# A change to a kernel

A Trainium2 kernel in raw Bass. Each change is traced through the code before it is run; then its result is given, and at the end why.

## The inputs

From the reference program:

~~~python
D_MODEL = 1024
BATCH = 1
SEQ = 512
DEPTH = 2
DEC_BATCH = 8
DEC_SEQ = 8
PAST_LEN = 4096
PAGE_SIZE = 128
EXPAND = 2
D_MIX = EXPAND * D_MODEL
HEAD_DIM = 64
H_A = D_MIX // (2 * HEAD_DIM)
H_B = D_MIX // (2 * HEAD_DIM)
H_KV_B = 2
R_B = H_B // H_KV_B
A_PATTERNS = ((128, 1), (512, 4), (2048, 16))
A_WINDOW = 2048
CMP_BLOCK = 32
CMP_HIDDEN = 128
SLC_BLOCK = 64
SLC_TOPN = 16
SLC_QBLOCK = 64
WIN_B = 512
WIN_QBLOCK = 128
C_DK = 128
C_DV = 128
H_C = D_MIX // C_DK
C_CHUNK = 64
N_EVEN = (DEPTH + 1) // 2
N_ODD = DEPTH // 2
ALPHA = (2 * DEPTH) ** 0.25
BETA = (8 * DEPTH) ** -0.25
SCALE = HEAD_DIM ** -0.5
LN_EPS = 1e-5
RMS_EPS = 1e-6
NEG = -1e30
FORCE = 1e4
AB_SIZES = (H_A * HEAD_DIM,) * 4 + (H_B * HEAD_DIM,) + (H_KV_B * HEAD_DIM,) * 6 + (H_B * HEAD_DIM, 3 * H_B)
AB_COLS = sum(AB_SIZES)
AB_OFFSETS = tuple(int(o) for o in np.cumsum(AB_SIZES)[:-1])
AB_VALUE_SLOTS = (2, 6, 8, 10)
kernel_name = 'hybrid_dilated_nsa_hgrn2_step'
~~~

The reference program's inputs, by name, type and shape:

~~~text
x_prompt: float32 [1, 512, 1024]
x_sample: float32 [8, 8, 1024]
cache_a_k: float32 [1, 8, 2048, 16, 64]
cache_a_v: float32 [1, 8, 2048, 16, 64]
cache_b_cmp_k: float32 [1, 320, 128, 2, 64]
cache_b_cmp_v: float32 [1, 320, 128, 2, 64]
cache_b_slc_k: float32 [1, 320, 128, 2, 64]
cache_b_slc_v: float32 [1, 320, 128, 2, 64]
cache_b_win_k: float32 [1, 8, 512, 2, 64]
cache_b_win_v: float32 [1, 8, 512, 2, 64]
state_c: float32 [1, 8, 16, 128, 128]
page_table: int32 [8, 32]
w_in_ab: float32 [1, 1024, 6960]
w_out_ab: float32 [1, 2048, 1024]
cmp_pe_k: float32 [1, 32, 64]
cmp_w1_k: float32 [1, 2048, 128]
cmp_w2_k: float32 [1, 128, 64]
cmp_pe_v: float32 [1, 32, 64]
cmp_w1_v: float32 [1, 2048, 128]
cmp_w2_v: float32 [1, 128, 64]
w_in_c: float32 [1, 1024, 8192]
c_norm_g: float32 [1, 2048]
w_out_c: float32 [1, 2048, 1024]
lb_param: float32 [2, 2048]
ln_g: float32 [2, 1024]
ln_b: float32 [2, 1024]
~~~

## The kernel

This version passes the check below. Parts that the changes do not touch are left out, as marked.

~~~python
from contextlib import ExitStack
import numpy as np
import concourse.bass as bass
from concourse import mybir
ALU = mybir.AluOpType
ACT = mybir.ActivationFunctionType
AX_X = mybir.AxisListType.X
F32 = mybir.dt.float32
I32 = mybir.dt.int32
U32 = mybir.dt.uint32
P = 128
D_MODEL = 1024
KD = D_MODEL // P
SEQ = 512
NB = 8
NT = 8
TS = NB * NT
TOK = SEQ + TS
TILES = SEQ // P
HD = 64
HA = 16
HB = 16
# ... lines 23 to 28 left out
CB = 32
# ... lines 30 to 43 left out
KC, VC, KS, VS, KW, VW = 5120, 5248, 5376, 5504, 5632, 5760
GB, GL, AB_COLS = 5888, 6912, 6960
# ... lines 46 to 53 left out
    kept, last = None, None
# ... lines 55 to 62 left out
        Space.last = self
# ... lines 64 to 67 left out
    def sb(self, name, shape, dt=F32):
        return self.stack.enter_context(self.nc.sbuf_tensor(f"{self.tag}_{name}", shape, dt))
    def bank(self, name, shape=(P, 512)):
# ... lines 71 to 76 left out
def turn_tokens(nc, rows, xT, ident, ident_in, page_loads, page_rows, ahead):
    with Space(nc, "t0") as s:
        x = s.sb("x", [P, TILES + 1, D_MODEL])
        turned = [s.bank(f"turned{b}", (P, 4, P)) for b in range(4)]
        x_ready = [s.sem(f"x_ready{m}") for m in range(TILES + 1)]
        turn_done, copied, ident_ready, pages_ready = (s.sem(n) for n in ("turn_done", "copied", "ident_ready", "pages_ready"))
        with nc.Block() as block:
# ... lines 84 to 108 left out
            def _(dve):
# ... lines 110 to 118 left out
                nc.vector.tensor_scalar(idx[:, :], pages[:, :], float(per), rest[:, 0:1], ALU.mult, ALU.add).then_inc(copied, 1)
                dve.wait_ge(copied, 2 * len(rows) + 1)
AB_UNITS = ([("b", KC, 408, 0, 0), ("b", KC + 408, 360, 0, 1)] + [("k", KA + 512 * i, 512, 0, i) for i in range(2)]
# ... lines 122 to 126 left out
    kind, c0, n, which, i = unit
    if kind in "qg" and which == 1:
# ... lines 129 to 133 left out
def project_ab(nc, xT, main, main_in, w_in, z, qT, gT, kv, kv_b, sgl, cmp_weights, pe_bias, pTc, vd, zs, ident, d, moved):
# ... lines 135 to 149 left out
        kind, c0, n, which, i = AB_UNITS[u]
        if kind in "qg" and which == 1:
# ... lines 152 to 167 left out
    with Space(nc, "pab") as s:
# ... lines 169 to 175 left out
        sc = gT[1][:, 0:2, :].rearrange("p a (b h n) -> p (a b) h n", b=2, h=HB)
# ... lines 177 to 180 left out
        same, diag = s.sb("same", [PBLK, P]), s.sb("diag", [P, HG])
# ... lines 182 to 184 left out
        turned, blocks_read, hid_done, h_ready, hid_read, m_done, kc_ready, vc_ready = (
            s.sem(n) for n in ("turned", "blocks_read", "hid_done", "h_ready", "hid_read", "m_done", "kc_ready", "vc_ready"))
        s_done, v_done, exp_in, exp_out, gate_ready, p_ready, t_done, line_sem = (
            s.sem(n) for n in ("s_done", "v_done", "exp_in", "exp_out", "gate_ready", "p_ready", "t_done", "line"))
        other_in, slot_in = s.sem("other_in"), [s.sem(f"slot_in{u}") for u in range(2)]
        PRODUCTS, ACT_READS, DVE_READS, SUMS = 8, 3, 5, 4
        pe_done, act_read, dve_read, sums, tokens = (s.sem(n) for n in ("pe_done", "act_read", "dve_read", "sums", "tokens"))
# ... lines 192 to 195 left out
        with nc.Block() as block:
# ... lines 197 to 213 left out
            def _(pe):
# ... lines 215 to 257 left out
                def turn_weights():
                    pe.wait_ge(p_ready, 1)
                    for g in range(KVB):
# ... lines 261 to 263 left out
                        last.then_inc(t_done, 1)
# ... lines 265 to 333 left out
            def places(u):
                kind, c0, cols, which, i = AB_UNITS[u]
# ... lines 336 to 344 left out
            def _(act):
                def silu(u):
                    at = 64 * u + KVB * PBLK
                    act.wait_ge(hid_done, u + 1)
                    nc.scalar.copy(pe_bias[u][:, :], bC[2][:, at:at + 1]).then_inc(hid_read, 1)
                    act.wait_ge(hid_read, u + 1)
                    nc.scalar.activation(h[:, u, :], bC[2][:, 64 * u:at], ACT.Silu, bias=pe_bias[u][:, :]).then_inc(h_ready, 1)
                def gates(u):
                    kind, c0, cols, which, i = AB_UNITS[u]
# ... lines 354 to 357 left out
                for u in range(NU):
# ... lines 359 to 364 left out
                    nc.scalar.copy(zs[u % 2][:, 0:n], bZ[:, 0:n]).then_inc(act_read, 1)
                    if u == 11:
                        act.wait_ge(exp_in, 1)
                        nc.scalar.activation(sc[:, :, :, :], sc[:, :, :, :], ACT.Exp).then_inc(exp_out, 1)
# ... lines 369 to 385 left out
            def _(dve):
# ... lines 387 to 399 left out
                def after(u, i):
# ... lines 401 to 442 left out
                    if (u, i) == (11, 4):
                        nc.vector.tensor_tensor(scf, scf, denf.unsqueeze(2).broadcast_to(flat), ALU.mult).then_inc(p_ready, 1)
                    if (u, i) == (12, 3):
                        for g in range(KVB):
                            dve.wait_ge(t_done, g + 1)
# ... lines 448 to 452 left out
                for u in range(NU):
                    (C11, C12, C21, C22), part, scale = places(u)
                    p0, d0 = PRODUCTS * u, DVE_READS * u
                    def add(out, bank, more):
                        nc.vector.scalar_tensor_tensor(out=out, in0=part(bank), scalar=scale, in1=more, op0=ALU.mult, op1=ALU.add).then_inc(dve_read, 1)
# ... lines 458 to 526 left out
class Norm:
# ... lines 528 to 541 left out
    STEPS = 8
    def vector(self, dve, line, m, n, x, acc):
        nc = self.nc
        for half in range(2):
            c = slice(512 * half, 512 * half + 512)
            line(nc.vector.scalar_tensor_tensor(out=self.r[0:n, c], in0=x[0:n, c], scalar=ALPHA,
                                                in1=acc[half][0:n, :], op0=ALU.mult, op1=ALU.add))
            line(nc.vector.bn_stats(self.stats[0:n, half, :], self.r[0:n, c]))
        line(nc.vector.bn_aggr(self.mv[0:n, :], self.stats[0:n, :, :]))
        nc.vector.tensor_scalar(self.rstd[0:n, 0:1], self.mv[0:n, 1:2], LN_EPS, None, ALU.add).then_inc(self.var_ready, 1)
        dve.wait_ge(self.std_ready, m + 1)
        line(nc.vector.reciprocal(self.rstd[0:n, 0:1], self.rstd[0:n, 1:2]))
        line(nc.vector.tensor_scalar(self.r[0:n, :], self.r[0:n, :], self.mv[0:n, 0:1], self.rstd[0:n, 0:1],
                                     ALU.subtract, ALU.mult))
        line(nc.vector.tensor_tensor(self.r[0:n, :], self.r[0:n, :], self.gain[0:n, :], ALU.mult))
    def scalar(self, act, m, n):
        act.wait_ge(self.var_ready, m + 1)
        self.nc.scalar.activation(self.rstd[0:n, 1:2], self.rstd[0:n, 0:1], ACT.Sqrt).then_inc(self.std_ready, 1)
def attend_prompt(nc, qT, gT, kv, kv_b, sgl, pTc, vd, ident, bias_p, out, finish, ahead):
# ... lines 561 to 573 stand in the diff
        bO = [s.bank(f"bO{u}") for u in range(2)]
        bias_in = [s.sem(f"bias_in{u}") for u in range(2)]
        t_done, t_read = ([s.sem(f"{n}{h}") for h in range(2)] for n in ("t_done", "t_read"))
        s_done, s_read, exp_done, den_ready, p_ready, key_ready, pv_done, o_read = (
# ... lines 578 to 603 stand in the diff
                def store(grp):
                    sp.wait_ge(o_read, grp + 1)
                    sp.dma_start(out[grp], gT[grp // 8][:, grp % 8, :]).then_inc(stored, 16)
                for grp in range(16):
                    if grp >= 2:
                        sp.wait_ge(s_read, 8 * (grp - 1 if grp - 2 < 8 else 8 + 2 * (grp - 9)))
                    sp.dma_start(bias[grp % 2][:, :, :], bias_p[grp]).then_inc(bias_in[grp % 2], 16)
                    if grp == 2:
# ... lines 612 to 618 stand in the diff
            @block.tensor
            def _(pe):
# ... lines 621 to 627 stand in the diff
                            pe.wait_ge(s_read, 2 * (i - 2) + h + 1)
# ... lines 629 to 684 stand in the diff
                            act.wait_ge(s_read, 2 * i + h + 1)
                            at = sc[i % RING][h][:, 0:cols]
                            nc.scalar.activation(at, at, ACT.Exp, bias=nmax[:, i % RING, h:h + 1], scale=-1.0,
                                                 accum_out=den[:, i % RING, h:h + 1]).then_inc(exp_done, 1)
                    ku = keys_step(i)
                    if ku is not None:
                        act.wait_ge(t_done[0], keys_place[ku] + 1)
                        if ku >= 2 and ku < 8:
                            act.wait_ge(s_done, 8 * (ku - 1))
# ... lines 694 to 740 stand in the diff
                for i in range(NJ):
                    u, m, cols = job(i)
                    kind, p, grp = UNITS[u]
                    pool.wait_ge(den_ready, i + 1)
                    for h in range(2):
                        at = sc[i % RING][h][:, 0:cols]
                        c = {"A": 0, "S": HB, "W": 2 * HB}[kind] + h * RB + p
                        gate = 1.0 if kind == "A" else sgl[:, m, c:c + 1]
                        nc.gpsimd.tensor_scalar(at, at, rden[:, i % RING, h:h + 1], gate, ALU.mult, ALU.mult).then_inc(p_ready, 1)
                finish(pool)
    def out_stored(sp):
        sp.wait_ge(stored, 16 * 16)
    return out_stored
def merge_ahead(h, w_rows, ahead):
    return ([(ahead[:, k * D_MODEL:(k + 1) * D_MODEL], w_rows[k * P:(k + 1) * P, :]) for k in range(MERGE_W)]
            + [(ahead[:, MERGE_W * D_MODEL + k * SEQ:MERGE_W * D_MODEL + (k + 1) * SEQ], h[k]) for k in range(MERGE_H)])
MERGE_W, MERGE_H = 3, 2
def merge(nc, h, z, o_a, o_cmp, o_slc, o_win, x_prompt, x_sample, w_out, ln_g, ln_b, x1, x1T, ident, arena, ahead_in, rows_stored, loads, next_weights, kept_rows, kept_in):
    n, rows = TS, slice(SEQ, TOK)
    with Space(nc, "mab") as s:
# ... lines 761 to 770 left out
        acc_s, turned = s.bank("acc_s"), [s.bank(f"turned{b}", (P, 4, P)) for b in range(3)]
# ... lines 772 to 777 left out
        ORDER = (0, 1, TILES, 2, 3)
        with nc.Block() as block:
            @block.sync
            def _(sp):
# ... lines 782 to 801 left out
                def keep_rows(i):
                    m = ORDER[i]
# ... lines 804 to 812 left out
            def _(act):
# ... lines 814 to 816 left out
                for b in range(4):
                    act.wait_ge(turn_done, b + 1)
                    nc.scalar.copy(hs[:, 4 * b:4 * b + 4, :], turned[b % 3][:, :, 0:n]).then_inc(turn_copied, 1)
                def turn_in(i):
                    m = ORDER[i]
                    k = P if m < TILES else n
                    for half in range(2):
                        f = 4 + 2 * i + half
                        act.wait_ge(turn_done, f + 1)
                        nc.scalar.copy(x1T[:, 4 * half:4 * half + 4, m * P:m * P + k], turned[f % 3][:, :, 0:k]).then_inc(turn_copied, 1)
# ... lines 827 to 829 left out
                nc.scalar.copy(y2[:, :], acc_s[n:P, :]).then_inc(y2_ready, 1)
# ... lines 831 to 838 left out
            def _(pool):
                pool.wait_ge(sig_ready, 2)
                Line(pool, pool_line)(nc.gpsimd.tensor_tensor(sig[:, 0, :], sig[:, 0, :], ins[:, 0, :], ALU.mult))
                nc.gpsimd.tensor_tensor(ins[:, 2, :], ins[:, 2, :], sig[:, 0, :], ALU.mult).then_inc(ha_ready, 1)
            @block.vector
            def _(dve):
# ... lines 845 to 852 left out
                nc.vector.tensor_tensor(ins[:, 1, :].rearrange("p (r g d) -> p g r d", g=KVB, d=HD),
                                        ins[:, 3, :].rearrange("p (g r d) -> p g r d", g=KVB, d=HD),
                                        sig[:, 1, :].rearrange("p (g r d) -> p g r d", g=KVB, d=HD), ALU.mult).then_inc(hb_ready, 1)
# ... lines 856 to 867 left out
            def _(pe):
                def place(f):
# ... lines 870 to 880 left out
                def turn(i):
                    m = ORDER[i]
                    k = P if m < TILES else n
                    pe.wait_ge(normed, i + 1)
                    for half in range(2):
                        bank = place(4 + 2 * i + half)
                        for j in range(4):
                            c = (4 * half + j) * P
                            last = nc.tensor.transpose(bank[:, j, 0:k], x1[0:k, m, c:c + P], ident[0:k, 0:k])
                        last.then_inc(turn_done, 1)
# ... lines 891 to 931 left out
def attend_sample_a(nc, z, cache_k, cache_v, o, on, ident, consts, arena, ring_in, new_in_ring, next_rows, idx, spare_in):
    NP, NF, NK, RING = HA // 2, 5, 10, 13
    KEYS = NK * P + NT
    QUAD = 4 * NT
    (kc, kl), (vc, vl) = cache_parts(cache_k), cache_parts(cache_v)
    with Space(nc, "sa") as s:
# ... lines 938 to 945 left out
        sc = [s.sb(f"sc{u}", [P, KEYS]) for u in range(2)]
        pT, pT_new = s.sb("pT", [P, NK, P]), s.sb("pT_new", [NT, P])
        bias, own = s.sb("bias", [P, KEYS]), s.sb("own", [P, 4, HD])
        nmax3, nmax, den, rden = s.sb("nmax3", [P, 3]), s.sb("nmax", [P, 1]), s.sb("den", [P, 1]), s.sb("rden", [P, 1])
        wide = s.sb("wide", [P, 4, HD])
        bT = [s.bank(f"bT{w}") for w in range(4)]
        bS = [s.bank(f"bS{i}") for i in range(3)]
        bO = s.bank("bO")
        slot_in = ring_in + [s.sem(f"slot_in{i}") for i in range(NF, RING)]
        new_in, copied = ([s.sem(f"{n}{u}") for u in range(2)] for n in ("new_in", "copied"))
        stored = [s.pool_dma_sem(f"stored{u}") for u in range(2)]
        bias_ready, zeroed, turned, scored, s_read, max_ready, exp_done = (
            s.sem(n) for n in ("bias_ready", "zeroed", "turned", "scored", "s_read", "max_ready", "exp_done"))
        den_ready, weighed, o_read, wide_ready, on_ready = (s.sem(n) for n in ("den_ready", "weighed", "o_read", "wide_ready", "on_ready"))
# ... lines 960 to 962 left out
        place = {part: at for at, part in enumerate(parts)}
# ... lines 964 to 975 left out
        with nc.Block() as block:
            @block.sync
            def _(sp):
                def load(at):
# ... lines 980 to 986 left out
                    if f < 4:
                        sp.dma_start(slot[:, :, :], big[b, :, 2 * f:2 * f + 2, :]).then_inc(slot_in[at % RING], 16)
                    else:
                        sp.dma_start(slot[:, :, :].rearrange("p r c -> p (r c)"), last[b, 96:128, 1, :, :]).then_inc(slot_in[at % RING], 16)
# ... lines 991 to 994 left out
                sp.dma_start(own[:, :, :].rearrange("p h d -> p (h d)"), consts["own_head"]).then_inc(bias_ready, 16)
# ... lines 996 to 1018 left out
            def _(pe):
# ... lines 1020 to 1023 left out
                def keys(b, f):
                    at = place[b, f]
                    pe.wait_ge(slot_in[at % RING], 16 * (at // RING) + 16)
# ... lines 1027 to 1034 left out
                def scores(b, f):
                    for e in range(2):
                        pe.wait_ge(copied[e], copies(key_fill(b, f, 3), e))
                    if b >= 1 and f % 2 == 0:
                        pe.wait_ge(s_read, 3 * (b - 1) + f // 2 + 1)
                    for half in range(2):
                        for c in range(4):
                            j, rows = 2 * c + half, slice(QUAD * c, QUAD * (c + 1))
                            last = nc.tensor.matmul(bS[f // 2][rows, 2 * P * (f % 2):2 * P * (f % 2 + 1)], q_own[:, b, j, :],
                                                    kT[(NF * b + f) % 3][:, j, :], start=(half == 0), stop=(half == 1))
                    if f == NF - 1:
                        for half in range(2):
                            for c in range(4):
                                j, rows = 2 * c + half, slice(QUAD * c, QUAD * (c + 1))
                                last = nc.tensor.matmul(bS[2][rows, 2 * P:2 * P + NT], q_own[:, b, j, :],
                                                        kT_new[:, j, b * NT:(b + 1) * NT], start=(half == 0), stop=(half == 1))
                    last.then_inc(scored, 1)
                def turn_weights(b):
                    pe.wait_ge(exp_done, b + 1)
# ... lines 1054 to 1060 left out
                def weigh(b):
                    for e in range(2):
                        pe.wait_ge(copied[e], copies(weight_fill(b, 2), e))
                    pe.wait_ge(new_in[b % 2], 16 * (b // 2) + 16)
                    if b >= 1:
                        pe.wait_ge(o_read, b)
                    for c in range(4):
                        rows, cols = slice(QUAD * c, QUAD * (c + 1)), slice(4 * HD * c, 4 * HD * (c + 1))
                        nc.tensor.matmul(bO[rows, 0:4 * HD], pT_new[:, rows], v_new[b % 2][:, cols], start=True, stop=False)
                    for f in range(NF):
                        at = place[b, NF + f]
                        pe.wait_ge(slot_in[at % RING], 16 * (at // RING) + 16)
                        for t in range(2):
                            for c in range(4):
                                rows, cols = slice(QUAD * c, QUAD * (c + 1)), slice(4 * HD * c, 4 * HD * (c + 1))
                                last = nc.tensor.matmul(bO[rows, 0:4 * HD], pT[:, 2 * f + t, rows], ring[at % RING][:, t, cols],
                                                        start=False, stop=(f == NF - 1 and t == 1))
                        last.then_inc(weighed, 1)
# ... lines 1079 to 1095 left out
            def copy_key(eng, copy, e, b, f):
                for i in range(4):
                    n = key_fill(b, f, i)
                    if n % 2 == e:
# ... lines 1100 to 1102 left out
                        copy(kT[(NF * b + f) % 3][:, 2 * i:2 * i + 2, :].rearrange("p j k -> p (j k)"), bT[n % 4][:, :]).then_inc(copied[e], 1)
# ... lines 1104 to 1116 left out
            def _(act):
                act.wait_ge(turned, 1)
                nc.scalar.copy(kT_new[:, :, :].rearrange("p j t -> p (j t)"), bT[0][:, :]).then_inc(copied[0], 1)
                for b in range(NB + 1):
                    for f in range(NF):
                        if b < NB:
                            copy_key(act, nc.scalar.copy, 0, b, f)
                        if f == 1 and b >= 1:
                            act.wait_ge(max_ready, b)
                            nc.scalar.activation(sc[(b - 1) % 2][:, :], sc[(b - 1) % 2][:, :], ACT.Exp, bias=nmax[:, :], scale=-1.0,
                                                 accum_out=den[:, :]).then_inc(exp_done, 1)
# ... lines 1128 to 1130 left out
            def _(dve):
# ... lines 1132 to 1138 left out
                def outputs(b):
                    dve.wait_ge(exp_done, b + 1)
# ... lines 1141 to 1143 left out
                    nc.vector.scalar_tensor_tensor(out=wide[:, :, :], in0=bO[:, 0:4 * HD].rearrange("p (h d) -> p h d", d=HD),
                                                   scalar=rden[:, :], in1=own[:, :, :], op0=ALU.mult, op1=ALU.mult).then_inc(o_read, 1)
                    dve.wait_ge(o_read, b + 1)
# ... lines 1147 to 1160 left out
                for b in range(NB + 1):
                    for f in range(NF):
# ... lines 1163 to 1168 left out
                        if f == 0 and b >= 1:
                            add_bias(b - 1, 2)
                            dve.wait_ge(s_read, 3 * b)
                            if b >= 2:
                                dve.wait_ge(exp_done, b - 1)
# ... lines 1174 to 1182 left out
def compress_sample(nc, z, pools, idx, weights, pe_bias, x, x_in, kc, vc, next_rows, first, first_in, qd, kT_new, loads, ident):
    NCHUNK, NU, FILLS = CB * HD // P, 2 * NB, 8
    ON_ACT = (2, 4, 6)
    pool_rows = [p.rearrange("e n (s c) g d -> (e n s) (c g d)", c=CB) for p in pools]
    with Space(nc, "cmp") as s:
# ... lines 1188 to 1194 left out
        bT, bH, bM = [s.bank(f"bT{u}") for u in range(4)], [s.bank(f"bH{u}") for u in range(2)], [s.bank(f"bM{u}") for u in range(2)]
        w_in, grouped, copied = ([s.sem(f"{n}{u}") for u in range(2)] for n in ("w_in", "grouped", "copied"))
        turned, h_done, h_ready, m_done, m_read = (s.sem(n) for n in ("turned", "h_done", "h_ready", "m_done", "m_read"))
# ... lines 1198 to 1204 left out
        with nc.Block() as block:
# ... lines 1206 to 1220 left out
            def _(pool):
                def gather(i):
                    b, u = divmod(i, 2)
                    pool.indirect_dma_start(x[u][:, :, :].rearrange("p c k -> p (c k)"), None, pool_rows[u],
                                            bass.IndirectOffsetOnAxis(ap=idx[:, b:b + 1], axis=0)).then_inc(x_in[u], 16)
# ... lines 1226 to 1295 left out
            def turn_in(engine, copy, i, f):
# ... lines 1297 to 1300 left out
                copy(xT[i % 2][:, 2 * f:2 * f + 2, :, :].rearrange("p k g n -> p (k g n)"), bT[f % 4][:, :]).then_inc(copied[e], 1)
# ... lines 1302 to 1347 left out
def attend_sample_b(nc, z, pools, idx, win_k, win_v, first, first_in, second, kc, vc, qd, kT_new, consts, const_ready, o_cmp, o_slc, o_win, ident, ahead):
    NKT, TC, GONE = CB, 8, -2e4
    NOLD = NKT * P
    pool_rows = [p.rearrange("e n (s c) g d -> (e n s) (c g d)", c=CB) for p in pools]
    wk, wv = (c.rearrange("e b (p c) g d -> (e b) p c (g d)", c=4) for c in (win_k, win_v))
    with Space(nc, "sb") as s:
        xk, xv = ([x, y] for x, y in zip(first, second))
# ... lines 1355 to 1357 left out
        sc, sc_w, pc = s.sb("sc", [P, NOLD + NT]), s.sb("sc_w", [P, 4 * P + NT]), s.sb("pc", [P, P])
        pT = [s.sb(f"pT{u}", [P, 4, P]) for u in range(4)]
# ... lines 1360 to 1369 left out
        bT, bS = [s.bank(f"bT{u}") for u in range(3)], [s.bank(f"bS{u}") for u in range(3)]
        bM, bO = s.bank("bM"), s.bank("bO")
        w_in, copied = ([s.sem(f"{n}{u}") for u in range(2)] for n in ("w_in", "copied"))
        stored = [s.pool_dma_sem(f"stored{u}") for u in range(2)]
        xk_in, xv_in = ([sem, s.pool_dma_sem(n)] for sem, n in zip(first_in, ("xk1_in", "xv1_in")))
        turned, scored, s_read, weighed, o_done, o_read = (
            s.sem(n) for n in ("turned", "scored", "s_read", "weighed", "o_done", "o_read"))
        c_done, cmax_ready, c_exp, pc_ready, g_done, sel_read, ad_ready, bd_ready = (
            s.sem(n) for n in ("c_done", "cmax_ready", "c_exp", "pc_ready", "g_done", "sel_read", "ad_ready", "bd_ready"))
        max_ready, exp_done, line_sem = (s.sem(n) for n in ("max_ready", "exp_done", "line"))
        fills = []
        for b in range(-1, NB + 1):
            mine, before, after = 0 <= b < NB, b >= 1, b + 1 < NB
            for kind, j in (("K", 0), ("K", 1), ("K", 2), ("P", 0), ("K", 3), ("P", 1), ("K", 4), ("P", 2), ("K", 5), ("Pc", 0),
                            ("P", 3), ("K", 6), ("P", 4), ("K", 7), ("P", 5), ("W", 0), ("P", 6), ("P", 7), ("Pw", 0), ("Pn", 0)):
                if kind in "KW" and mine:
                    fills.append((kind, b, j, int(kind == "K" and j in (0, 1, 2, 3, 5, 7))))
# ... lines 1387 to 1390 left out
        number = {f[:3]: n for n, f in enumerate(fills)}
        engine = [f[3] for f in fills]
# ... lines 1393 to 1397 left out
        with nc.Block() as block:
            @block.sync
            def _(sp):
                def load(b):
# ... lines 1402 to 1406 left out
                    for j, c in enumerate((VS, VW)):
                        sp.dma_start(v_new[u][:, j, :], z[SEQ + b * NT:SEQ + (b + 1) * NT, c:c + P]).then_inc(w_in[u], 16)
                def store(b):
                    sp.wait_ge(o_read, b + 1)
                    for j, dst in enumerate((o_cmp, o_slc, o_win)):
                        sp.dma_start(dst[SEQ + b * NT:SEQ + (b + 1) * NT, :].rearrange("t (h d) -> h t d", d=HD),
                                     ob[b % 2][:, j, :]).then_inc(stored[b % 2], 16)
                for b in range(NB):
                    load(b)
                    if b == 1:
                        s.clear_last(sp)
                    if b >= 2:
                        store(b - 2)
                ahead(sp)
                for b in (NB - 2, NB - 1):
                    store(b)
            @block.gpsimd
            def _(pool):
                def gather(b, x, rows, ready):
                    pool.indirect_dma_start(x[b % 2][:, :, :].rearrange("p c k -> p (c k)"), None, rows,
                                            bass.IndirectOffsetOnAxis(ap=idx[:, b:b + 1], axis=0)).then_inc(ready[b % 2], 16)
# ... lines 1428 to 1447 stand in the diff
            def _(pe):
                def begin(n):
                    if n >= 3:
                        e, count = copies(n - 3)
                        pe.wait_ge(copied[e], count)
                    return bT[n % 3]
                def wait_copy(*fill):
                    e, count = copies(number[fill])
                    pe.wait_ge(copied[e], count)
                def own(b):
                    return qd[:, b, :, :, :].rearrange("p g r t -> p (g r t)")
                def blocks(b):
                    if b >= 1:
                        pe.wait_ge(sel_read, b)
                    nc.tensor.matmul(bM[:, 0:P], own(b), kc[:, b, :], start=True, stop=True).then_inc(c_done, 1)
                def groups(b):
                    pe.wait_ge(pc_ready, b + 1)
                    nc.tensor.matmul(bM[:, P:2 * P], group[:, :], pc[:, :], start=True, stop=True).then_inc(g_done, 1)
                    bank = begin(number["Pc", b, 0])
                    nc.tensor.transpose(bank[:, 0:P], pc[:, :], ident[:, :]).then_inc(turned, 1)
                def keys(b, j):
                    if j == 0:
                        pe.wait_ge(xk_in[b % 2], 16 * (b // 2) + 16)
                    bank = begin(number["K", b, j])
                    for t in range(4):
                        last = nc.tensor.transpose(bank[:, t * P:(t + 1) * P], xk[b % 2][:, 4 * j + t, :], ident[:, :])
                    last.then_inc(turned, 1)
                def window_keys(b):
                    pe.wait_ge(w_in[b % 2], 64 * (b // 2) + 64)
                    bank = begin(number["W", b, 0])
# ... lines 1478 to 1480 left out
                def scores(b, j):
                    n = score_no(b, j)
                    if n >= 3:
                        pe.wait_ge(s_read, n - 2)
                    bank = bS[n % 3]
                    if j == "n":
                        for i in range(2):
                            last = nc.tensor.matmul(bank[:, i * NT:(i + 1) * NT], own(b), kT_new[:, i, b * NT:(b + 1) * NT], start=True, stop=True)
                    elif j == "w":
                        wait_copy("W", b, 0)
                        last = nc.tensor.matmul(bank[:, :], own(b), kT_w[:, :], start=True, stop=True)
                    else:
                        wait_copy("K", b, j)
                        last = nc.tensor.matmul(bank[:, :], own(b), kT[:, 512 * j:512 * (j + 1)], start=True, stop=True)
                    last.then_inc(scored, 1)
                def turn(b, j):
                    pe.wait_ge(exp_done, 5 * b + j // 2 + 1)
                    bank = begin(number["P", b, j])
                    for t in range(4):
                        last = nc.tensor.transpose(bank[:, t * P:(t + 1) * P], sc[:, (4 * j + t) * P:(4 * j + t + 1) * P], ident[:, :])
                    last.then_inc(turned, 1)
                def turn_window(b):
                    pe.wait_ge(exp_done, 5 * b + 5)
                    bank = begin(number["Pw", b, 0])
# ... lines 1505 to 1507 left out
                def turn_new(b):
                    bank = begin(number["Pn", b, 0])
                    nc.tensor.transpose(bank[0:NT, 0:P], sc[:, NOLD:NOLD + NT], ident[:, :])
                    nc.tensor.transpose(bank[0:NT, P:2 * P], sc_w[:, 4 * P:4 * P + NT], ident[:, :]).then_inc(turned, 1)
                def weigh(b, j):
                    if j == 0:
                        pe.wait_ge(xv_in[b % 2], 16 * (b // 2) + 16)
                        if b >= 1:
                            pe.wait_ge(o_read, b)
                    wait_copy("P", b, j)
                    for t in range(4):
                        for g in range(KVB):
                            r = slice(HD * g, HD * g + HD)
                            last = nc.tensor.matmul(bO[r, HD:2 * HD], pT[j % 4][:, t, r], xv[b % 2][:, 4 * j + t, r],
                                                    start=(j == 0 and t == 0), stop=False)
                    last.then_inc(weighed, 1)
                def weigh_rest(b):
# ... lines 1525 to 1527 left out
                    for g in range(KVB):
                        r = slice(HD * g, HD * g + HD)
                        nc.tensor.matmul(bO[r, HD:2 * HD], pT_n[:, 0, r], v_new[b % 2][:, 0, r], start=False, stop=True)
                    for t in range(4):
                        for g in range(KVB):
                            r = slice(HD * g, HD * g + HD)
                            nc.tensor.matmul(bO[r, 2 * HD:3 * HD], pT_w[:, t, r], xwv[b % 2][:, t, r], start=(t == 0), stop=False)
                    for g in range(KVB):
                        r = slice(HD * g, HD * g + HD)
# ... lines 1537 to 1572 left out
            def _(act):
                def copy(dst, *fill, rows=P, cols=4 * P):
                    n = number[fill]
                    act.wait_ge(turned, n + 1)
                    nc.scalar.copy(dst, bT[n % 3][0:rows, 0:cols]).then_inc(copied[0], 1)
# ... lines 1578 to 1585 left out
                def exp(b, i):
                    c = slice(1024 * i, 1024 * i + 1024 + (NT if i == 3 else 0))
                    nc.scalar.activation(sc[:, c], sc[:, c], ACT.Exp, bias=nmax[:, 0:1], scale=-1.0, accum_out=den4[:, b % 2, i:i + 1]).then_inc(exp_done, 1)
                for b in range(-1, NB + 1):
# ... lines 1590 to 1593 left out
                    if before:
                        act.wait_ge(max_ready, b)
                        if b >= 3:
                            act.wait_ge(o_read, b - 2)
# ... lines 1598 to 1613 left out
                    if before:
                        nc.scalar.activation(sc_w[:, :], sc_w[:, :], ACT.Exp, bias=nmax[:, 1:2], scale=-1.0, accum_out=den[:, (b - 1) % 2, 2:3]).then_inc(exp_done, 1)
# ... lines 1616 to 1629 left out
            def _(dve):
# ... lines 1631 to 1637 left out
                def copy_keys(b, j):
# ... lines 1639 to 1642 left out
                    nc.vector.tensor_copy(kT[:, 512 * j:512 * (j + 1)], bT[n % 3][:, :]).then_inc(copied[1], 1)
# ... lines 1644 to 1646 left out
                def block_weights(b):
# ... lines 1648 to 1650 left out
                    nc.vector.scalar_tensor_tensor(out=pc[:, :], in0=pc[:, :], scalar=TINY, in1=pc[:, :],
                                                   op0=ALU.is_ge, op1=ALU.mult).then_inc(pc_ready, 1)
# ... lines 1653 to 1666 left out
                def add_bias(b, j):
# ... lines 1668 to 1673 left out
                    if b >= 1:
                        dve.wait_ge(turned, number[{"w": ("Pw", b - 1, 0), "n": ("Pn", b - 1, 0)}.get(j, ("P", b - 1, j))] + 1)
# ... lines 1676 to 1684 left out
                def outputs(b):
                    dve.wait_ge(exp_done, 5 * b + 5)
# ... lines 1687 to 1691 left out
                    nc.vector.tensor_tensor(ob[b % 2][:, :, :], bO[:, 0:3 * HD].rearrange("p (j d) -> p j d", d=HD),
                                            rden[:, :].unsqueeze(2).broadcast_to([P, 3, HD]), ALU.mult).then_inc(o_read, 1)
# ... lines 1694 to 1727 left out
def recurrence(nc, xT, w_in, consts, const_ready, state0, state_p, state_s, oT, ident, moves, arena, ahead_in, next_weights, next_rows, next_in, bR, spare, spare_free):
# ... lines 1729 to 1732 left out
    with Space(nc, "rec") as s:
# ... lines 1734 to 1762 left out
        bS, bA, bU, bO, bX = (s.bank(n) for n in ("bS", "bA", "bU", "bO", "bX"))
# ... lines 1764 to 1781 left out
        turned, own_turned, pairs_done = (s.sem(n) for n in ("turned", "own_turned", "pairs_done"))
# ... lines 1783 to 1791 left out
        with nc.Block() as block:
# ... lines 1793 to 1827 left out
            def _(pe):
# ... lines 1829 to 1971 left out
                def own_state(h, b):
                    own = nc.tensor.matmul(bS[:, b * NT:(b + 1) * NT], st0[h % 2][:, b, :], q_in[h % 2][:, SEQ + b * NT:SEQ + (b + 1) * NT],
                                           start=False, stop=True, skip_group_check=True)
                    if b == NB - 1:
                        own.then_inc(os_done, 1)
# ... lines 1977 to 2021 left out
            def _(act):
# ... lines 2023 to 2030 left out
                def copy(h, n, to):
                    act.wait_ge(product_done, PRODUCTS * h + (1, 3, 9, 11)[n])
                    nc.scalar.copy(to, bR[0][:, 0:SEQ // 2]).then_inc(copied, 1)
                for h in range(HC + 1):
# ... lines 2035 to 2037 left out
                    if before:
# ... lines 2039 to 2041 left out
                        nc.scalar.copy(rows[h % 2][:, :], bS[:, 0:2 * P]).then_inc(rows_ready, 1)
                    if behind:
# ... lines 2044 to 2046 left out
                        nc.scalar.copy(v[:, :, :].rearrange("p m v -> p (m v)"), bO[:, :]).then_inc(v_read, 1)
# ... lines 2048 to 2120 left out
            def _(dve):
# ... lines 2122 to 2220 left out
                def far_exponents(h):
                    if h >= 1:
                        dve.wait_ge(pairs_done, h)
                    for i, width in enumerate(LEVELS):
                        half = width // 2
                        c, f = split(cum[:, 0:SEQ], width), split(far[:, i, :], width)
                        turn = c[:, :, half - 1:half].broadcast_to([P, SEQ // width, half])
# ... lines 2228 to 2317 left out
def project_out(nc, oT, w_out, x1, kept_rows, ln_g, ln_b, y_rows, ahead, begun, all_stored):
    AHEAD = len(ahead)
    n = TS
    with Space(nc, "out") as s:
# ... lines 2322 to 2329 left out
        ORDER = (0, 1, TILES, 2, 3)
# ... lines 2331 to 2410 left out
def build(nc, d):
    with ExitStack() as top:
        Space.kept, Space.last = top, None
# ... lines 2414 to 2419 left out
        ident = keep(top, "ident", [P, P])
# ... lines 2421 to 2423 left out
        per = PAGE // CB
# ... lines 2425 to 2430 left out
        with ExitStack() as s:
            hT = [keep(s, f"gT{i}", [P, 8, SEQ]) for i in range(2)]
            kv = [a[:, :].rearrange("p (m c) -> p m c", m=TILES) for a in arena[0:2]]
            qT = [arena[2][:, :].rearrange("p (g t) -> p g t", g=8), keep(s, "qT1", [P, 8, SEQ])]
            kv_b = keep(s, "kv_b", [P, TILES, GB - KC + 3 * HB])
# ... lines 2436 to 2469 left out
            first_in, sb_const_ready = [sem(f"first_{n}_in") for n in "kv"], sem("sb_const_ready")
# ... lines 2471 to 2551 left out
def pair_masks():
    s, t = np.arange(P)[:, None], np.arange(P)[None, :]
    own = (s // NT == t // NT) & (s <= t)
# ... lines 2555 to 2571 left out
~~~

## The check

Each version is built for the chip and then run in the instruction-level simulator with its race detector on. The run must end, and the outputs must be finite and agree with the reference within bounds. A version can fail by a data race, a semaphore race, a deadlock, NaN or inf, wrong values, a read of memory that it has not written, or a refusal by the build. The simulator fills memory that was never written with NaN and refuses most reads of bytes that still belong to an earlier tile.

## Change 1, to the kernel above

~~~diff
--- before.py
+++ after.py
@@ -561,13 +561,14 @@
     UNITS = [("A", p, p) for p in range(8)] + [(kind, r, 8 + r) for r in range(RB) for kind in "SW"]
     NU, NJ = len(UNITS), TILES * len(UNITS)
     KEYS_OF = {u for u, (kind, p, grp) in enumerate(UNITS) if kind == "A" or p == 0}
-    LAG, RING, AHEAD = 4, 5, 1
+    LAG, RING, TURNED, BEHIND = 3, 4, 4, 5
+    ORDER = (1, 3, 0, 2)
     with Space(nc, "ap") as s:
         bias = [s.sb(f"bias{u}", [P, 2, SEQ]) for u in range(2)]
         kT_a = [s.sb(f"kTa{u}", [P, SEQ]) for u in range(2)]
         kT_b = {"S": s.sb("kTs", [P, SEQ]), "W": s.sb("kTw", [P, SEQ])}
         sc = [[s.sb(f"sc{u}{h}", [P, SEQ]) for h in range(2)] for u in range(RING)]
-        pT = [[s.sb(f"pT{u}{h}", [P, TILES, SEQ]) for h in range(2)] for u in range(2)]
+        pT = [s.sb(f"pT{u}", [P, 2 * SEQ]) for u in range(TURNED)]
         nmax, den, rden = (s.sb(n, [P, RING, 2]) for n in ("nmax", "den", "rden"))
         bS = [[s.bank(f"bS{u}{h}") for h in range(2)] for u in range(2)]
         bT = [s.bank(f"bT{h}") for h in range(2)]
@@ -578,26 +579,26 @@
             s.sem(n) for n in ("s_done", "s_read", "exp_done", "den_ready", "p_ready", "key_ready", "pv_done", "o_read"))
         stored = s.pool_dma_sem("stored")
         place, keys_place, n_keys = {}, {}, {}
-        turn = 0
+        n_turned = 0
         for i in range(-4, NJ + LAG):
+            if 0 <= i - LAG < NJ:
+                place[i - LAG] = n_turned
+                n_turned += 1
             if i % TILES == 0 and i // TILES + 1 in KEYS_OF:
-                keys_place[i // TILES + 1] = turn
+                keys_place[i // TILES + 1] = n_turned
                 n_keys[i // TILES + 1] = len(n_keys) + 1
-                turn += 1
-            if 0 <= i - LAG < NJ:
-                place[i - LAG] = turn
-                turn += 1
+                n_turned += 1
         def job(i):
-            u, m = divmod(i, TILES)
+            u, m = i // TILES, ORDER[i % TILES]
             return u, m, (m + 1) * P
         def keys_of(u):
             kind, p, grp = UNITS[u]
             return kT_a[p % 2] if kind == "A" else kT_b[kind]
         def keys_step(i):
             return i // TILES + 1 if i % TILES == 0 and i // TILES + 1 in KEYS_OF else None
-        def done_unit(i):
-            return (i - LAG - 1) // TILES if 0 <= i - LAG - 1 < NJ and (i - LAG - 1) % TILES == TILES - 1 else None
-        STEPS = range(-4, NJ + LAG + 2)
+        def half_of(i, half):
+            return pT[i % TURNED][:, 0:2 * job(i)[2]].rearrange("p (b q) -> p b q", q=P)[:, :, HD * half:HD * half + HD]
+        STEPS = range(-4, NJ + BEHIND + 1)
         with nc.Block() as block:
             @block.sync
             def _(sp):
@@ -612,7 +613,7 @@
                         s.clear_last(sp)
                     if grp >= 4:
                         store(grp - 4)
-                sp.wait_ge(pv_done, 8)
+                sp.wait_ge(pv_done, TILES * 8)
                 ahead(sp)
                 for grp in range(12, 16):
                     store(grp)
@@ -621,7 +622,7 @@
                 def scores(i):
                     u, m, cols = job(i)
                     kind, p, grp = UNITS[u]
-                    if m == 0 and u in KEYS_OF:
+                    if i % TILES == 0 and u in KEYS_OF:
                         pe.wait_ge(key_ready, n_keys[u])
                     for h in range(2):
                         if i >= 2:
@@ -629,56 +630,74 @@
                         r = slice(HD * h, HD * h + HD)
                         nc.tensor.matmul(bS[i % 2][h][:, 0:cols], qT[0 if kind == "A" else 1][r, p, m * P:(m + 1) * P],
                                          keys_of(u)[r, 0:cols], start=True, stop=True).then_inc(s_done, 1)
-                for i in STEPS:
-                    if 0 <= i + AHEAD < NJ:
-                        scores(i + AHEAD)
-                    ku = keys_step(i)
-                    if ku is not None:
-                        kind, p, grp = UNITS[ku]
-                        if keys_place[ku]:
-                            pe.wait_ge(t_read[0], keys_place[ku])
-                        for m in range(TILES):
-                            if kind == "A":
-                                own = kv[0][:, m, p * P:(p + 1) * P]
-                            else:
-                                c = {"S": KS - KC, "W": KW - KC}[kind]
-                                own = kv_b[:, m, c:c + P]
-                            last = nc.tensor.transpose(bT[0][:, m * P:(m + 1) * P], own, ident[:, :])
-                        last.then_inc(t_done[0], 1)
-                    if 0 <= i - LAG < NJ:
-                        u, m, cols = job(i - LAG)
-                        for h in range(2):
-                            pe.wait_ge(p_ready, 2 * (i - LAG) + h + 1)
-                            at = place[i - LAG] if h == 0 else i - LAG
-                            if at:
-                                pe.wait_ge(t_read[h], at)
-                            for j in range(m + 1):
-                                last = nc.tensor.transpose(bT[h][:, j * P:(j + 1) * P], sc[(i - LAG) % RING][h][:, j * P:(j + 1) * P], ident[:, :])
-                            last.then_inc(t_done[h], 1)
-                    u = done_unit(i)
-                    if u is not None:
-                        kind, p, grp = UNITS[u]
-                        pe.wait_ge(t_read[0], place[TILES * u + 3] + 1)
-                        pe.wait_ge(t_read[1], TILES * u + 4)
-                        out = bO[grp % 2]
+                def turn(i):
+                    u, m, cols = job(i)
+                    pe.wait_ge(p_ready, 2 * i + 2)
+                    if place[i]:
+                        pe.wait_ge(t_read[0], place[i])
+                    if i:
+                        pe.wait_ge(t_read[1], i)
+                    for h in range(2):
+                        for j in range(m + 1):
+                            for half in range(2):
+                                r, at = slice(HD * half, HD * half + HD), (h * (m + 1) + j) * HD
+                                last = nc.tensor.transpose(bT[half][:, at:at + HD], sc[i % RING][h][r, j * P:(j + 1) * P], ident[r, r])
+                                if h == 1 and j == m:
+                                    last.then_inc(t_done[half], 1)
+                def turn_keys(u):
+                    kind, p, grp = UNITS[u]
+                    if keys_place[u]:
+                        pe.wait_ge(t_read[0], keys_place[u])
+                    for m in range(TILES):
+                        if kind == "A":
+                            own = kv[0][:, m, p * P:(p + 1) * P]
+                        else:
+                            c = {"S": KS - KC, "W": KW - KC}[kind]
+                            own = kv_b[:, m, c:c + P]
+                        last = nc.tensor.transpose(bT[0][:, m * P:(m + 1) * P], own, ident[:, :])
+                    last.then_inc(t_done[0], 1)
+                def weigh(i):
+                    u, m, cols = job(i)
+                    kind, p, grp = UNITS[u]
+                    pe.wait_ge(t_read[0], place[i] + 1)
+                    pe.wait_ge(t_read[1], i + 1)
+                    out = bO[grp % 2]
+                    if i % TILES == 0:
                         if kind != "W" and grp >= 2:
                             pe.wait_ge(o_read, grp - 1)
                         if kind == "S":
                             for h in range(2):
                                 nc.tensor.matmul(out[HD * h:HD * h + HD, :], vd[:, h, p, :], pTc[h][:, :], start=True, stop=False)
-                        for j in range(TILES):
-                            for h in range(2):
-                                if kind == "A":
-                                    own = kv[1][:, j, p * P + HD * h:p * P + HD * h + HD]
-                                else:
-                                    c = {"S": VS - KC, "W": VW - KC}[kind] + HD * h
-                                    own = kv_b[:, j, c:c + HD]
-                                last = nc.tensor.matmul(out[HD * h:HD * h + HD, j * P:], own, pT[u % 2][h][:, j, j * P:],
-                                                        start=(kind == "A" and j == 0), stop=(kind != "S" and j == TILES - 1))
-                        last.then_inc(pv_done, 1)
+                    for j in range(m + 1):
+                        for h in range(2):
+                            if kind == "A":
+                                own = kv[1][:, j, p * P + HD * h:p * P + HD * h + HD]
+                            else:
+                                c = {"S": VS - KC, "W": VW - KC}[kind] + HD * h
+                                own = kv_b[:, j, c:c + HD]
+                            last = nc.tensor.matmul(out[HD * h:HD * h + HD, m * P:(m + 1) * P], own, pT[i % TURNED][:, h * cols + j * P:h * cols + (j + 1) * P],
+                                                    start=(kind == "A" and j == 0), stop=(j == m and (kind == "A" or kind == "W" and i % TILES == TILES - 1)))
+                    last.then_inc(pv_done, 1)
+                for i in STEPS:
+                    if 0 <= i - LAG < NJ:
+                        turn(i - LAG)
+                    if 0 <= i + 1 < NJ:
+                        scores(i + 1)
+                    ku = keys_step(i)
+                    if ku is not None:
+                        turn_keys(ku)
+                    if 0 <= i - BEHIND < NJ:
+                        weigh(i - BEHIND)
             @block.scalar
             def _(act):
                 for i in STEPS:
+                    if 0 <= i - LAG < NJ:
+                        j = i - LAG
+                        u, m, cols = job(j)
+                        act.wait_ge(t_done[0], place[j] + 1)
+                        if j >= TURNED:
+                            act.wait_ge(pv_done, j - TURNED + 1)
+                        nc.scalar.copy(half_of(j, 0), bT[0][:, 0:cols].rearrange("p (b q) -> p b q", q=HD)).then_inc(t_read[0], 1)
                     if 0 <= i < NJ:
                         u, m, cols = job(i)
                         for h in range(2):
@@ -694,47 +713,42 @@
                         nc.scalar.copy(keys_of(ku)[:, :], bT[0][:, :]).then_inc(t_read[0], 1)
                         act.wait_ge(t_read[0], keys_place[ku] + 1)
                         act.sem_inc(key_ready, 1)
-                    if 0 <= i - LAG < NJ:
-                        u, m, cols = job(i - LAG)
-                        act.wait_ge(t_done[0], place[i - LAG] + 1)
-                        if u >= 2:
-                            act.wait_ge(pv_done, u - 1)
-                        nc.scalar.copy(pT[u % 2][0][:, 0:m + 1, m * P:(m + 1) * P],
-                                       bT[0][:, 0:cols].rearrange("p (j q) -> p j q", q=P)).then_inc(t_read[0], 1)
             @block.vector
             def _(dve):
                 for i in STEPS:
                     if 0 <= i < NJ:
                         u, m, cols = job(i)
                         kind, p, grp = UNITS[u]
-                        if m == 0 and kind != "W":
+                        if i % TILES == 0 and kind != "W":
                             dve.wait_ge(bias_in[grp % 2], 16 * (grp // 2) + 16)
                         for h in range(2):
                             dve.wait_ge(s_done, 2 * i + h + 1)
-                            if i >= RING:
-                                dve.wait_ge(t_done[h], (place[i - RING] if h == 0 else i - RING) + 1)
+                            if i >= RING and h == 0:
+                                dve.wait_ge(t_done[0], place[i - RING] + 1)
+                                dve.wait_ge(t_done[1], i - RING + 1)
                             nc.vector.tensor_tensor_reduce(out=sc[i % RING][h][:, 0:cols], in0=bS[i % 2][h][:, 0:cols],
                                                            in1=bias[grp % 2][:, h, SEQ - cols:SEQ], scale=-1.0, scalar=3e38,
                                                            op0=ALU.add, op1=ALU.min,
                                                            accum_out=nmax[:, i % RING, h:h + 1]).then_inc(s_read, 1)
                     if 0 <= i - 1 < NJ:
-                        dve.wait_ge(exp_done, 2 * (i - 1) + 2)
+                        dve.wait_ge(exp_done, 2 * i)
                         if i - 1 >= RING:
                             dve.wait_ge(p_ready, 2 * (i - 1 - RING) + 2)
                         nc.vector.reciprocal(rden[:, (i - 1) % RING, :], den[:, (i - 1) % RING, :]).then_inc(den_ready, 1)
                     if 0 <= i - LAG < NJ:
-                        u, m, cols = job(i - LAG)
-                        dve.wait_ge(t_done[1], i - LAG + 1)
-                        if u >= 2:
-                            dve.wait_ge(pv_done, u - 1)
-                        nc.vector.tensor_copy(pT[u % 2][1][:, 0:m + 1, m * P:(m + 1) * P],
-                                              bT[1][:, 0:cols].rearrange("p (j q) -> p j q", q=P)).then_inc(t_read[1], 1)
-                    u = done_unit(i - 1)
-                    if u is not None and UNITS[u][0] != "S":
+                        j = i - LAG
+                        u, m, cols = job(j)
+                        dve.wait_ge(t_done[1], j + 1)
+                        if j >= TURNED:
+                            dve.wait_ge(pv_done, j - TURNED + 1)
+                        nc.vector.tensor_copy(half_of(j, 1), bT[1][:, 0:cols].rearrange("p (b q) -> p b q", q=HD)).then_inc(t_read[1], 1)
+                    if 0 <= i - BEHIND - 1 < NJ and (i - BEHIND - 1) % TILES == TILES - 1:
+                        u = (i - BEHIND - 1) // TILES
                         kind, p, grp = UNITS[u]
-                        dve.wait_ge(pv_done, u + 1)
-                        g = gT[0 if kind == "A" else 1][:, p, :]
-                        nc.vector.tensor_tensor(g, bO[grp % 2][:, :], g, ALU.mult).then_inc(o_read, 1)
+                        if kind != "S":
+                            dve.wait_ge(pv_done, TILES * u + TILES)
+                            g = gT[0 if kind == "A" else 1][:, p, :]
+                            nc.vector.tensor_tensor(g, bO[grp % 2][:, :], g, ALU.mult).then_inc(o_read, 1)
                 dve.wait_ge(o_read, 16)
             @block.gpsimd
             def _(pool):
@@ -1428,20 +1442,16 @@
                 pool.wait_ge(w_in[0], 64)
                 for x, rows, ready in ((xk, pool_rows[0], xk_in), (xv, pool_rows[1], xv_in)):
                     gather(1, x, rows, ready)
-                def distances(b):
+                for b in range(NB):
                     pool.wait_ge(ad_ready, b + 1)
                     if b >= 2:
                         pool.wait_ge(s_read, score_no(b - 2, 7) + 1)
                     for j in range(TC):
                         nc.gpsimd.tensor_tensor(bd[b % 2][:, 4 * j:4 * j + 4, :], ad[:, :].unsqueeze(1).broadcast_to([P, 4, P]),
                                                 slope_c[:, 4 * j:4 * j + 4].unsqueeze(2).broadcast_to([P, 4, P]), ALU.add).then_inc(bd_ready, 1)
-                distances(0)
-                for b in range(NB - 1):
-                    distances(b + 1)
-                    if b + 2 < NB:
-                        pool.wait_ge(turned, number["K", b, 7] + 1)
-                        gather(b + 2, xk, pool_rows[0], xk_in)
-                    if b >= 1:
+                    if b >= 1 and b + 1 < NB:
+                        pool.wait_ge(turned, number["K", b - 1, 7] + 1)
+                        gather(b + 1, xk, pool_rows[0], xk_in)
                         pool.wait_ge(weighed, TC * b)
                         gather(b + 1, xv, pool_rows[1], xv_in)
             @block.tensor
~~~

### Trace

1. The diff, in order.
- Constants: LAG 4→3, RING 5→4, AHEAD goes, and TURNED 4, BEHIND 5 and ORDER (1,3,0,2) come in. `pT` becomes four [128,1024] tiles. `sc`, `nmax`, `den` and `rden` shrink to four slots.
- Place table: the job's number is now taken before the keys' number. `job` permutes m, `half_of` is new, and STEPS runs to NJ+5.
- SP: `pv_done` 8 → 32.
- PE: `turn` transposes 64-row halves, half 0 into bT[0] and half 1 into bT[1]. `weigh` runs per job, so `pv_done` counts jobs. The order is turn, scores, keys, weigh.
- ACT: the bT[0] copy moves to the front. DVE: new waits, a strided copy from bT[1], and a new unit end.
- `attend_sample_b`, gpsimd: the bd loop is merged and the xv gather moves.

2. Space: the old pT took 4·4·512·4 = 32 KiB per partition and the new takes 4·4 KiB = 16 KiB. `sc` drops by 4 KiB. Space shrinks.

3. Do the numbers in `place` match the order on bT[0]? Step -4: keys 0 get 0. Step 0: keys 1 get 1. Step 3: job 0 gets 2. Step 4: job 1 gets 3, then keys 2 get 4. PE runs `turn(i - LAG)`, then scores, then `turn_keys(ku)`. ACT copies the job, does the exp, then copies keys. Both orders match. `turn(0)` waits t_read[0] ≥ 2, which is both key copies. bT[1] has jobs only, so `wait_ge(t_read[1], i)` is exact.

4. Layout of a turned job. For m=3 the input is `sc[..][h][r, j*P:(j+1)*P]`, [64,128], and the output is [128,64] at (4h+j)·64, ending at 512 fp32, one bank. The identity `ident[r, r]` starts on the same partition as its input and is a true identity for both halves. `half_of` sends block b=h(m+1)+j to pT columns 128b+64·half. `weigh` reads `h * cols + j * P` = 128(h(m+1)+j), all 128 queries. For m=0 blocks 0 and 1 fill 256 columns. Every column read was written by the two copies.

5. Do two row tiles write one bank? The Trainium skill's PSUM page says that TensorE writes from different row tiles of one tiling mode into one bank × quadrant collide. Rows 0–63 go only to bT[0] and rows 64–127 only to bT[1]. The full-height key transpose into bT[0] follows job copies through `wait_ge(t_read[0], keys_place[u])`. Closed by `bT[half]`. In `scores` each h keeps its own bank. In `weigh` the two h are column tiles on different quadrants.

6. Does the completion increment cover the whole half? It sits on h==1, j==m, the last transpose of each half. The TensorE page states that matmuls complete in program order, so all earlier ones are covered.

7. Written-bits in bO. For A, each m starts at j==0 and stops at j==m. m=3's start clears the bank's bits after m=1 is complete, and bits are cleared, not data. m=0 has start and stop in one matmul. No partial sum of the same h is open when a start comes. For S, only the `vd` matmuls start, each over 512 columns of its 64 partitions. All S and W jobs then have start=False and add. W's stop falls at i%4==3, m=2, j=2, for both h. An uneven point: the stop covers 128 of the 512 columns. The removed code also opened over 512 and stopped over columns 384–511, and the bits do not depend on stop. The sums are right.

8. Is bO reused too early? `weigh` at i%4==0 waits o_read ≥ grp-1. For grp 2 that is 1, group 0 read. W skips the wait and continues the bank of S. DVE waits `TILES * u + TILES` and skips S. For u=9 it reads after 40 jobs. The last job 63 (NU=16, NJ=64) is weighed at step 68 and its unit is read at step 69. STEPS ends at 69 inclusive.

9. pT reuse. The copy of job j needs `pv_done` ≥ j-3, so job j-4 was weighed. Job 4: value 1. Both ACT and DVE hold that wait. PE reads with t_read[0] ≥ place+1 and t_read[1] ≥ i+1. The two copies write disjoint columns of one tile, so they need no order.

10. sc with four slots. DVE writes job i over job i-4, whose two halves each read both h. DVE waits at h==0 for `t_done[0]` ≥ place[i-4]+1 and `t_done[1]` ≥ i-3. h==1 follows those waits on the same queue, so both h are protected.

11. Small slots. nmax of i-4 was read by exp(i-4). t_done of i-4 implies p_ready, then den_ready, then exp_done, so the new write is ordered. den of i-4 is read by the reciprocal before den_ready, and exp(i) waits on s_read of score i, which lies behind the same chain. rden is held by `wait_ge(p_ready, 2 * (i - 1 - RING) + 2)`. The exp wait `2 * i` equals the old 2(i-1)+2.

12. Can the steps block in a ring? PE step i: turn(i-3) needs Pool's job i-3, which needs DVE's reciprocal at step i-2 and ACT's exp at step i-3. It also needs the copies of step i-1. DVE score i-1 needs scores from PE step i-2. DVE score i needs turn(i-4), PE step i-1. ACT's copy at step i needs turn(i-3), PE step i, and weigh(i-7), PE step i-2. weigh(i-5) needs copies of step i-2. At grp 2, weigh(8) is at step 13 and its o_read comes at DVE step 9. Every wait points backward, or to a PE action earlier in the same step.

13. Keys and bias. kT_a of ku is overwritten after s_done ≥ 8(ku-1), all scores of unit ku-2. `scores` waits for key_ready at i%TILES==0, the unit's first job, now m=1. The bias wait moved to i%TILES==0 too, necessary because m==0 is third. SP's s_read thresholds count whole units, so ORDER does not matter. grp 10: 80 reads = ten units.

14. `sp.wait_ge(pv_done, TILES * 8)` = 32 is the end of unit 7, the old meaning. All A scores and key turns precede it on PE. The list inside `ahead` is not printed.

15. Pool in `attend_sample_b`. Gathers of xk: old b+2 for b=0..5, after turned K of b. New b+1 for b=1..6, after K of b-1: the same pairs 2..7. xv: b+1 with weighed 8b for b=1..6, unchanged pairs, but now before distances(b+1) instead of after it. Could weigh(b-1) need bd(b+1)? The fills list puts P of b-1 beside K of b. The scores there need add_bias(b), and bd(b) was issued earlier in the same iteration. xv slot (b+1)%2 was last read by weigh(b-1), and 8b weighs cover it. bd reuse still waits for `score_no(b - 2, 7) + 1`. The PE and DVE loop bodies are left out, and no printed line shows a need for bd(b+1) before weigh(b-1) ends.

16. Operand rules. The copies read one PSUM tensor with unit inner step and write fp32 to SBUF. Both engines may do so. ACT reads bank bT[0] and DVE bT[1], while PE's `turn` waits for both t_read before writing either.

17. Weighing: every new count resolves. The riskiest new access is the overwrite of `sc[i % RING][h]` with a ring of four while each bT half reads both heads. It is closed by the pair of t_done waits at h == 0. The remaining doubt lies in the unseen loops of `attend_sample_b` and in the partial stop in bO. The forecast is a pass.

Verdict before the run: it passes the check (chance of passing: 87 in 100).

### Result

The version passed the check. It also gave the right result on a Trainium2 chip.

## Why change 1 passed

A near version failed with a data race:

~~~text
PsumBankConflict: PSUM bank conflict (core 0): PE WRITE(ap_bT0) and the earlier PE WRITE(ap_bT0) both use PSUM bank 4, partitions 0-31, and nothing orders them: the earlier instruction is PE instruction #1277 and engine PE is only synchronized with PE instructions through #1272. PSUM collision: two Tensor Engine matmuls from different row tiles (stationary operands at SBUF partitions 0 and 64, tiling mode 64x128) write the same PSUM bank quadrant (partitions 0-127 and 0-127) without ordering. The PE array runs different row tiles of one tiling mode concurrently; on trn2 this is NRT error 1004 (PSUM_COLLISION) at 4 or more fp32 columns per matmul and silently wrong sums at 1-2 columns.
[cut]
~~~

From that version to this one (the hunks that bear on the fault; 2 others are left out):

~~~diff
--- before.py
+++ after.py
@@ -597,4 +597,6 @@
         def keys_step(i):
             return i // TILES + 1 if i % TILES == 0 and i // TILES + 1 in KEYS_OF else None
+        def half_of(i, half):
+            return pT[i % TURNED][:, 0:2 * job(i)[2]].rearrange("p (b q) -> p b q", q=P)[:, :, HD * half:HD * half + HD]
         STEPS = range(-4, NJ + BEHIND + 1)
         with nc.Block() as block:
@@ -636,11 +638,11 @@
                     if i:
                         pe.wait_ge(t_read[1], i)
-                    for j in range(m + 1):
-                        for h, half in ((0, 0), (1, 1), (0, 1), (1, 0)):
-                            r = slice(HD * half, HD * half + HD)
-                            last = nc.tensor.transpose(bT[h][:, j * P + HD * half:j * P + HD * half + HD],
-                                                       sc[i % RING][h][r, j * P:(j + 1) * P], ident[r, r])
-                            if j == m and half == 1 - h:
-                                last.then_inc(t_done[h], 1)
+                    for h in range(2):
+                        for j in range(m + 1):
+                            for half in range(2):
+                                r, at = slice(HD * half, HD * half + HD), (h * (m + 1) + j) * HD
+                                last = nc.tensor.transpose(bT[half][:, at:at + HD], sc[i % RING][h][r, j * P:(j + 1) * P], ident[r, r])
+                                if h == 1 and j == m:
+                                    last.then_inc(t_done[half], 1)
                 def turn_keys(u):
                     kind, p, grp = UNITS[u]
@@ -696,5 +698,5 @@
                         if j >= TURNED:
                             act.wait_ge(pv_done, j - TURNED + 1)
-                        nc.scalar.copy(pT[j % TURNED][0][:, 0:cols], bT[0][:, 0:cols]).then_inc(t_read[0], 1)
+                        nc.scalar.copy(half_of(j, 0), bT[0][:, 0:cols].rearrange("p (b q) -> p b q", q=HD)).then_inc(t_read[0], 1)
                     if 0 <= i < NJ:
                         u, m, cols = job(i)
@@ -722,6 +724,7 @@
                         for h in range(2):
                             dve.wait_ge(s_done, 2 * i + h + 1)
-                            if i >= RING:
-                                dve.wait_ge(t_done[h], (place[i - RING] if h == 0 else i - RING) + 1)
+                            if i >= RING and h == 0:
+                                dve.wait_ge(t_done[0], place[i - RING] + 1)
+                                dve.wait_ge(t_done[1], i - RING + 1)
                             nc.vector.tensor_tensor_reduce(out=sc[i % RING][h][:, 0:cols], in0=bS[i % 2][h][:, 0:cols],
                                                            in1=bias[grp % 2][:, h, SEQ - cols:SEQ], scale=-1.0, scalar=3e38,
@@ -739,5 +742,5 @@
                         if j >= TURNED:
                             dve.wait_ge(pv_done, j - TURNED + 1)
-                        nc.vector.tensor_copy(pT[j % TURNED][1][:, 0:cols], bT[1][:, 0:cols]).then_inc(t_read[1], 1)
+                        nc.vector.tensor_copy(half_of(j, 1), bT[1][:, 0:cols].rearrange("p (b q) -> p b q", q=HD)).then_inc(t_read[1], 1)
                     if 0 <= i - BEHIND - 1 < NJ and (i - BEHIND - 1) % TILES == TILES - 1:
                         u = (i - BEHIND - 1) // TILES
~~~

The easiest break is in `turn`. Each score tile is transposed in two 64-row halves, which are row tiles starting at SBUF partitions 0 and 64. The message and the Trainium skill's PSUM page state the same rule: different row tiles of one tiling mode may not write one PSUM bank × quadrant unordered.

The near version wrote `bT[h]` with both halves, in the order `((0, 0), (1, 1), (0, 1), (1, 0))`. Bank `ap_bT0` therefore took half 0 and then half 1 of `sc[..][0]` with no wait between. The message reports this as two PE writes with stationary operands at partitions 0 and 64. The pair is likely those two transposes, since it names no source line.

This version writes `bT[half]`, so each bank receives one row tile per job. The full-height key transposes into `bT[0]` are separated by `pe.wait_ge(t_read[0], place[i])` and `pe.wait_ge(t_read[0], keys_place[u])`.

The new split makes each bank hold both heads. `half_of` therefore interleaves the two copies back into `pT`. The reuse of `sc` also waits at `h == 0` for both `t_done[0]` and `t_done[1]`.

The trace in hindsight. The forecast was right. Step 5 decided it: it stated the row-tile rule and closed it with `bT[half]`. Step 17 ranked the `sc` overwrite as riskier, yet the near run broke on the row tiles.

Step 8 is false where it says "NU=16, NJ=64". UNITS has 8 A entries plus 8 × 2 S and W entries, so NU is 24 and NJ is 96. The last job is 95, weighed at step 100 and read at step 101, and STEPS ends at 101, so its conclusion stands.

Step 12 ends too broadly with "Every wait points backward, or to a PE action earlier in the same step". ACT's exp of job i waits `s_read` at `2 * i + h + 1`, which DVE raises in the same step i. DVE's score i comes first in its step and needs only PE work of earlier steps and, where it waits for `bias_in`, SP's bias load, whose own waits name DVE work of earlier units, so no ring forms and the conclusion stands.

Step 15 rested partly on left-out PE and DVE loops. The pass settles that doubt for the simulator, and the right result on the chip agrees. The doubt about the partial stop in bO is settled likewise.

To carry over. When transposes or matmuls are split into row halves, check for each PSUM bank × quadrant that different row tiles of one tiling mode do not write it unordered. Then check that the copies and the source-reuse waits follow the new bank assignment.
